# A change to a kernel

A Trainium2 kernel in Tile. Each change is traced through the code before it is run; then its result is given, and at the end why.

## The inputs

From the reference program:

~~~python
D_MODEL = 1024
BATCH = 1
SEQ = 1024
DEPTH = 2
GRID_W = 64
CTX_LEN = 256
D_MIX = D_MODEL
D_RET = D_MIX // 2
D_RWKV = D_MIX - D_RET
HEAD_DIM = 64
N_RET_HEADS = D_RET // HEAD_DIM
N_RWKV_HEADS = D_RWKV // HEAD_DIM
RET_CHUNK = 128
LORA_W = 64
LORA_A = 64
SHIFT_K = 3
D_SHIFT = 3 * D_RWKV + LORA_W + LORA_A
D_IN = 4 * D_RET + D_SHIFT + D_RWKV
ROPE_BASE = 10000.0
NORM_EPS = 1e-6
RWKV_GN_EPS = 64e-5
IN_SPLITS = [D_RET, 2 * D_RET, 3 * D_RET, 4 * D_RET, 4 * D_RET + D_SHIFT]
RWKV_SPLITS = [D_RWKV, 2 * D_RWKV, 3 * D_RWKV, 3 * D_RWKV + LORA_W]
kernel_name = 'hymba_retention_rwkv7_prefix_dit'
_drawn_inputs = setup_inputs
def setup_inputs(seed: int = 0) -> dict:
    key = jax.random.key(seed)
    ks = jax.random.split(key, 24)
    f32 = jnp.float32
    nrm = lambda k, shape, s: jax.random.normal(k, shape, f32) * s
    x = nrm(ks[0], (BATCH, SEQ, D_MODEL), 1.0)
    c = nrm(ks[1], (BATCH, D_MODEL), 1.0)
    ctx = nrm(ks[2], (BATCH, CTX_LEN, D_MODEL), 1.0)
    c_ctx = nrm(ks[3], (D_MODEL,), 1.0)
    norm_w = 1.0 + nrm(ks[4], (DEPTH, D_MODEL), 0.05)
    w_mod = nrm(ks[5], (DEPTH, D_MODEL, 3 * D_MODEL), 0.5 * D_MODEL ** -0.5)
    b_mod = nrm(ks[6], (DEPTH, 3 * D_MODEL), 0.02)
    w_in = nrm(ks[7], (DEPTH, D_MODEL, D_IN), D_MODEL ** -0.5)
    base_lg = jnp.asarray(np.log(1.0 - 2.0 ** (-5.0 - np.arange(N_RET_HEADS))).astype(np.float32))
    ret_log_gamma = base_lg * jnp.exp(nrm(ks[8], (DEPTH, 2, N_RET_HEADS), 0.1))
    ret_norm_w = 1.0 + nrm(ks[9], (DEPTH, D_RET), 0.05)
    base_shift = jnp.array([0.25, 0.5, 0.25], f32)[:, None]
    rwkv_shift_w = base_shift + nrm(ks[10], (DEPTH, SHIFT_K, D_SHIFT), 0.1)
    rwkv_w0 = jnp.linspace(-4.0, 1.0, D_RWKV, dtype=f32) + nrm(ks[11], (DEPTH, 2, D_RWKV), 0.2)
    rwkv_w2 = nrm(ks[12], (DEPTH, 2, LORA_W, D_RWKV), 0.5 * LORA_W ** -0.5)
    rwkv_a0 = nrm(ks[13], (DEPTH, 2, D_RWKV), 0.1)
    rwkv_a2 = nrm(ks[14], (DEPTH, 2, LORA_A, D_RWKV), 0.5 * LORA_A ** -0.5)
    rwkv_k_k = 0.85 + nrm(ks[15], (DEPTH, D_RWKV), 0.05)
    rwkv_k_a = 1.0 + nrm(ks[16], (DEPTH, D_RWKV), 0.05)
    rwkv_r_k = nrm(ks[17], (DEPTH, N_RWKV_HEADS, HEAD_DIM), 0.1)
    rwkv_ln_w = 1.0 + nrm(ks[18], (DEPTH, D_RWKV), 0.05)
    rwkv_ln_b = nrm(ks[19], (DEPTH, D_RWKV), 0.02)
    w_out = nrm(ks[20], (DEPTH, D_MIX, D_MODEL), D_MIX ** -0.5)
    final_norm_w = 1.0 + nrm(ks[21], (D_MODEL,), 0.05)
    return {'x': x, 'c': c, 'ctx': ctx, 'c_ctx': c_ctx, 'norm_w': norm_w, 'w_mod': w_mod,
            'b_mod': b_mod, 'w_in': w_in, 'ret_log_gamma': ret_log_gamma, 'ret_norm_w': ret_norm_w,
            'rwkv_shift_w': rwkv_shift_w, 'rwkv_w0': rwkv_w0, 'rwkv_w2': rwkv_w2, 'rwkv_a0': rwkv_a0,
            'rwkv_a2': rwkv_a2, 'rwkv_k_k': rwkv_k_k, 'rwkv_k_a': rwkv_k_a, 'rwkv_r_k': rwkv_r_k,
            'rwkv_ln_w': rwkv_ln_w, 'rwkv_ln_b': rwkv_ln_b, 'w_out': w_out, 'final_norm_w': final_norm_w}
def setup_inputs(seed=0):
    import zlib
    import numpy as np
    out = dict(_drawn_inputs(seed))
    spreads = {}
    factors = {'ret_norm_w': 5.714,
     'rwkv_w2': 3.35,
     'rwkv_a0': 6.0,
     'rwkv_k_k': 4.043,
     'rwkv_k_a': 2.911,
     'rwkv_ln_w': 5.803,
     'rwkv_ln_b': 8.0}
    for name, (base, spread) in spreads.items():
        noise = np.random.default_rng([zlib.crc32(name.encode()), seed]).standard_normal(out[name].shape)
        drawn = base * np.exp(spread * noise) if base else spread * noise
        out[name] = __import__('jax').numpy.asarray(drawn.astype(out[name].dtype))
    for name, factor in factors.items():
        out[name] = (out[name] * factor).astype(out[name].dtype)
    return out
~~~

## The kernel

This version passes the check below. Parts that the changes do not touch are left out, as marked.

~~~python
import itertools
import math
from contextlib import ExitStack
import numpy as np
import concourse.bass as bass
import concourse.tile as tile
from concourse import mybir
from concourse._compat import with_exitstack
F32 = mybir.dt.float32
F32R = mybir.dt.float32r
F16 = mybir.dt.float16
AF = mybir.ActivationFunctionType
ALU = mybir.AluOpType
AX = mybir.AxisListType
PSUM = bass.MemoryType.PSUM
DRAM = bass.MemoryType.DRAM
D = 1024
SEQ = 1024
CTX = 256
TOK = SEQ + CTX
NT = TOK // 128
DEPTH = 2
DH = 64
HALF = 512
NP = 4
GRID_W = 64
EPS = 1e-6
GN_EPS = 64e-5
C2 = 0.5 * math.exp(-0.5)
COL_Q, COL_K, COL_V, COL_G = 0, 512, 1024, 1536
COL_RW = 2048
COL_LORA = COL_RW + 1536
COL_GW = COL_RW + 1664
CHUNKS = [(0, 256), (256, 768), (768, 1280)]
CONV = [(0, 256, 0, 256), (256, 512, 256, 514), (512, 768, 511, 769), (768, 1024, 767, 1025), (1024, 1280, 1022, 1280)]
R_SHIFT, R_W0, R_A0, R_KA, R_KK, R_RK, R_LNW, R_LNB, R_RET = 0, 39, 47, 55, 59, 63, 67, 71, 75
N_ROWS = 79
LIVE = 3
LOOK = 2
def shape_constants():
# ... lines 41 to 43 left out
    m1 = np.zeros((128, 2, 128), np.float32)
# ... lines 45 to 52 left out
        same = (i[:, None] // (2 * b)) == (i[None] // (2 * b))
# ... lines 54 to 62 left out
    j = np.arange(128, dtype=np.float32)
    rel = j[None, :] - j[:, None]
    c["c_rel"] = np.stack([np.maximum(rel, 0), np.maximum(-rel, 0), 1.0 * (rel >= 0), 1.0 * (rel <= 0)], 1).astype(np.float32)
    c["c_qd"] = np.broadcast_to(np.stack([j + 1, 128 - j])[None], (128, 2, 128)).astype(np.float32).copy()
    c["c_kd"] = np.stack([127 - j, j], 1).astype(np.float32)
    nf = 16
    inv = (10000.0 ** (-np.arange(nf, dtype=np.float32) / nf)).astype(np.float32)
    t = np.arange(SEQ)
    cos = np.zeros((128, SEQ), np.float32)
    sin = np.zeros((128, SEQ), np.float32)
    for ch in range(128):
        e = ch % 64
        pos = (t // GRID_W if e < 32 else t % GRID_W).astype(np.float32)
        ang = (pos * inv[e % 16]).astype(np.float32)
        cos[ch] = np.cos(ang)
        sin[ch] = np.sin(ang) * (-1.0 if (e % 32) < 16 else 1.0)
# ... lines 79 to 81 left out
CONST_SHAPES = {k: v.shape for k, v in shape_constants().items()}
@with_exitstack
def hybrid_kernel(ctx: ExitStack, tc: tile.TileContext, a: dict, out: bass.AP, dbg: dict | None = None):
    nc = tc.nc
    dbg = dbg or {}
    ctx.enter_context(nc.allow_non_contiguous_dma(reason="strided slices"))
    const = ctx.enter_context(tc.tile_pool(name="const", bufs=1))
    lay = ctx.enter_context(tc.tile_pool(name="lay", bufs=1))
    hp = ctx.enter_context(tc.tile_pool(name="hp", bufs=1))
    wp = ctx.enter_context(tc.tile_pool(name="wp", bufs=1))
    pre = ctx.enter_context(tc.tile_pool(name="pre", bufs=1))
    psb = {}
    bufs_scan = dict(pj=2, m=2, inv=2, sq=2)
    bufs_dense = dict(pj=4, ch=2, sq=2)
    def banks(kind):
        if psb.get("kind") != kind:
            if psb:
                psb["cm"].__exit__(None, None, None)
            psb["cm"] = tc.tile_pool(name="ps", bufs=1, space=PSUM)
            psb["pool"] = psb["cm"].__enter__()
            psb["kind"] = kind
    def bank(tag, name):
        n = (bufs_scan if psb["kind"] == "scan" else bufs_dense)[tag]
        return psb["pool"].tile([128, 512], F32, tag=tag, name=name, bufs=n)
    banks("dense")
    ctx.callback(lambda: psb["cm"].__exit__(None, None, None))
    dram = ctx.enter_context(tc.tile_pool(name="dram", bufs=1, space=DRAM))
    def pj(name="pj"):
        return bank("pj", name)
    def pch(name="pch"):
        return bank("ch", name)
    def psq(name="psq"):
        return bank("sq", name)
    load = nc.sync.dma_start
    def behind(ins, first):
        tc.add_manual_dep(ins.ins, first.ins.name, mybir.DependencyInfo(mybir.DependencyClass.NoSync, mybir.DependencyReason.DATA),
                          reason="the first product of a bank clears its written bits")
    def cload(name, shape, dt=F32):
        t = const.tile(shape, F32, name=name)
        load(t, a[name])
        return t
    ident = cload("c_id", [128, 128])
    m1mask = cload("c_m1", [128, 2, 128])
    bones = cload("c_bo", [128, 128])
    kdix = cload("c_kd", [128, 2])
    id16 = const.tile([128, 64], F16, name="id16")
    lvm = const.tile([128, 2, 6, 64], F16, name="lvm")
    with tc.tile_pool(name="ctmp", bufs=1) as ctmp:
        lv32 = ctmp.tile([128, 768], F32, name="lv32")
        load(lv32, a["c_lv"])
        nc.vector.tensor_copy(lvm.rearrange("p d n t -> p (d n t)"), lv32)
        nc.vector.tensor_copy(id16[0:64], ident[0:64, 0:64])
        nc.vector.tensor_copy(id16[64:128], ident[64:128, 64:128])
    mhalf = const.tile([128, 1], F32, name="mhalf")
    nc.vector.memset(mhalf, -0.5)
    ones = const.tile([128, 64], F32, name="ones")
    nc.vector.memset(ones, 1.0)
    rowf = const.tile([128, 1], F32, name="rowf")
    nc.vector.memset(rowf, 1.0)
    nc.vector.memset(rowf[0:64], -0.5)
    bones2 = const.tile([128, 2], F32, name="bones2")
    nc.vector.tensor_copy(bones2, bones[:, 0:128:64])
    ring = {}
    at = {}
    def make_rings(sp):
        ring["cs"] = [sp.tile([128, 2, 2, 66], F32, name=f"cs{n}") for n in range(2)]
        ring["hi"] = [sp.tile([128, 2, 2, 128], F16, name=f"hib{n}") for n in range(2)]
        ring["wz"] = [sp.tile([128, 2, 2, 128], F32, name=f"wz{n}") for n in range(2)]
        for nm in ring:
            for t in ring[nm]:
                nc.gpsimd.memset(t, 0.0)
            at[nm] = 0
        at["lane"] = 0
    def turn(key):
        at[key] += 1
        return ring[key][(at[key] - 1) % len(ring[key])]
    def dscr(shape, name):
        return dram.tile(shape, F32, name=name)
# ... lines 160 to 166 left out
    def pow_mhalf(dst, src):
        n = 1
        for s in src.shape[1:]:
            n *= s
        m = mhalf
        if len(src.shape) == 2:
            b = m.to_broadcast([128, src.shape[1]])
        else:
            b = m.unsqueeze(2).to_broadcast([128, src.shape[1], src.shape[2]])
        nc.gpsimd.tensor_tensor(dst, src, b, ALU.pow)
    def adaln(pool):
        crow = pool.tile([16, 128], F32, name="crow")
        for k in range(8):
            load(crow[2 * k:2 * k + 1, :], a["c"][0:1, 128 * k:128 * k + 128])
            load(crow[2 * k + 1:2 * k + 2, :], a["c_ctx"][128 * k:128 * k + 128].unsqueeze(0))
        p = pj("pcT")
        nc.tensor.transpose(p[:, 0:16], crow, ident[0:16, 0:16])
        th = pool.tile([128, 16], F32, name="cth")
        nc.scalar.activation(th, p[:, 0:16], AF.Tanh, scale=0.5)
        sl = pool.tile([128, 16], F32, name="csl")
        nc.vector.scalar_tensor_tensor(sl, th, 1.0, p[:, 0:16], ALU.add, ALU.mult)
        nc.vector.tensor_scalar(sl, sl, 0.5, None, ALU.mult)
        for l in range(DEPTH):
            for half in range(2):
                c0 = half * 1536
                pt = [pj(f"pmod{n}") for n in range(3)]
                for k in range(8):
                    wm = pool.tile([128, 1536], F32, tag="wm", name="wm", bufs=3)
# ... lines 195 to 198 left out
                bm = pool.tile([2, 1536], F32, tag="bm", name="bm", bufs=2)
                load(bm, a["b_mod"][l:l + 1, c0:c0 + 1536].to_broadcast([2, 1536]))
                ms = pool.tile([2, 1536], F32, tag="ms", name="ms", bufs=2)
# ... lines 202 to 205 left out
    with tc.tile_pool(name="ada", bufs=1) as apool:
        adaln(apool)
    def w_block(src, c0, n=128):
        halves = []
        for hf in range(2):
            hi = wp.tile([128, 4, 128], F32R, tag="whi", name="whi", bufs=3)
            lo = wp.tile([128, 4, 128], F32R, tag="wlo", name="wlo", bufs=3)
            for qt in range(2):
                ks = slice(2 * qt, 2 * qt + 2)
                r0 = 512 * hf + 256 * qt
                raw = wp.tile([128, 2, 128], F32, tag="wraw", name="wraw", bufs=2)
                load(raw, src[r0:r0 + 256, c0:c0 + 128].rearrange("(k p) n -> p k n", p=128))
                nc.scalar.copy(hi[:, ks], raw)
                nc.gpsimd.tensor_tensor(lo[:, ks], raw, hi[:, ks].bitcast(F32), ALU.subtract)
            halves.append((hi, lo))
        return halves
    for l in range(DEPTH):
# ... lines 223 to 225 left out
        prow = lay.tile([N_ROWS, 128], F32, tag="prow", name="prow")
# ... lines 227 to 235 left out
        prm = lay.tile([128, N_ROWS], F32, tag="prm", name="prm")
        nc.vector.tensor_copy(prm, pp[:, 0:N_ROWS])
        hprm = lay.tile([128, 24], F32, tag="hprm", name="hprm")
        nc.vector.tensor_scalar(hprm[:, 0:20], prm[:, R_W0:R_W0 + 20], 0.5, None, ALU.mult)
        nc.vector.tensor_scalar(hprm[:, 20:24], prm[:, R_RET:R_RET + 4], 0.5, None, ALU.mult)
        ka2 = lay.tile([128, 4], F32, tag="ka2", name="ka2")
        nc.vector.tensor_scalar(ka2, prm[:, R_KA:R_KA + 4], -0.5, 1.0, ALU.mult, ALU.add)
        def shw(i, b):
            return prm[:, R_SHIFT + 13 * i + b:R_SHIFT + 13 * i + b + 1]
        def pcol(r, p):
            return prm[:, r + p:r + p + 1]
        def hw0(d, p):
            return hprm[:, 4 * d + p:4 * d + p + 1]
        def ha0(d, p):
            return hprm[:, 8 + 4 * d + p:8 + 4 * d + p + 1]
        def hka(p):
            return hprm[:, 16 + p:17 + p]
        def hret(p):
            return hprm[:, 20 + p:21 + p]
        h_hi = hp.tile([128, 8, TOK], F32R, tag="hhi", name="h_hi")
        h_lo = hp.tile([128, 8, TOK], F32R, tag="hlo", name="h_lo")
        with tc.tile_pool(name="ln", bufs=1) as ln:
            nwb = ln.tile([128, D], F32, name="nwb")
            load(nwb, a["norm_w"][l:l + 1, :].to_broadcast([128, D]))
            mods = {}
            for i, s in ((1, "c"), (0, "l")):
                shb = ln.tile([128, D], F32, name=f"shb{s}")
                scb = ln.tile([128, D], F32, name=f"scb{s}")
                load(shb, mod_d[l][i:i + 1, 0:D].to_broadcast([128, D]))
                load(scb, mod_d[l][i:i + 1, D:2 * D].to_broadcast([128, D]))
                nc.vector.scalar_tensor_tensor(scb, scb, 1.0, nwb, ALU.add, ALU.mult)
                mods[s] = (shb, scb)
            for tb in range(NT):
# ... lines 269 to 274 left out
                xt = ln.tile([128, D], F32, tag="xt", name="xt", bufs=2)
                load(xt, src)
                junk = ln.tile([128, D], F32, tag="junk", name="junk", bufs=2)
                ss = ln.tile([128, 1], F32, tag="ss", name="ss", bufs=3)
                nc.scalar.activation(junk, xt, AF.Square, accum_out=ss)
                rs = ln.tile([128, 1], F32, tag="rs", name="rs", bufs=3)
                nc.vector.tensor_scalar(ss, ss, 1.0 / D, EPS, ALU.mult, ALU.add)
                pow_mhalf(rs, ss)
                shb, scb = mods["c" if tb < 2 else "l"]
                hn = ln.tile([128, D], F32, tag="hn", name="hn", bufs=2)
                nc.vector.scalar_tensor_tensor(hn, xt, rs, scb, ALU.mult, ALU.mult)
                nc.vector.tensor_tensor(hn, hn, shb, ALU.add)
                for q in range(2):
                    p = pj("ptr")
                    for k in range(4):
                        kk = 4 * q + k
                        nc.tensor.transpose(p[:, 128 * k:128 * k + 128], hn[:, 128 * kk:128 * kk + 128], ident)
                    pv = p.rearrange("p (k t) -> p k t", k=4)
                    dh = h_hi[:, 4 * q:4 * q + 4, 128 * tb:128 * tb + 128]
                    nc.scalar.copy(dh, pv)
                    nc.vector.tensor_tensor(h_lo[:, 4 * q:4 * q + 4, 128 * tb:128 * tb + 128], pv,
                                            dh.bitcast(F32), ALU.subtract)
        def project(*args):
            for _ in project_steps(*args):
                pass
        def project_steps(c0, pieces, sink):
            halves = w_block(w_in, c0)
            for piece in pieces:
                t0, t1 = piece[0], piece[1]
                m0, m1 = piece[2:] if len(piece) == 4 else (t0, t1)
                p = pj("pproj")
                n = m1 - m0
                for hf in range(2):
                    hi, lo = halves[hf]
                    for k in range(4):
                        kk = 4 * hf + k
                        first, stop = kk == 0, kk == 7
                        nc.tensor.matmul(p[:, 0:n], hi[:, k, :], h_hi[:, kk, m0:m1], start=first, stop=False)
                        nc.tensor.matmul(p[:, 0:n], hi[:, k, :], h_lo[:, kk, m0:m1], start=False, stop=False)
                        nc.tensor.matmul(p[:, 0:n], lo[:, k, :], h_hi[:, kk, m0:m1], start=False, stop=stop)
                sink(p, m0, t0, t1)
                yield
        def conv(dst, p, m0, t0, t1, b):
            o, n = t0 - m0, t1 - t0
            a0 = 1 if t0 in (0, CTX) else 0
            a1 = 1 if t1 in (CTX, TOK) else 0
            nc.scalar.activation(dst, p[:, o:o + n], AF.Copy, scale=shw(1, b))
            nc.vector.scalar_tensor_tensor(dst[:, a0:n], p[:, o - 1 + a0:o + n - 1], shw(0, b), dst[:, a0:n], ALU.mult, ALU.add)
            nc.vector.scalar_tensor_tensor(dst[:, 0:n - a1], p[:, o + 1:o + n + 1 - a1], shw(2, b), dst[:, 0:n - a1],
                                           ALU.mult, ALU.add)
        def gate_sink(dst, pool):
            def sink(p, m0, t0, t1):
                n = t1 - t0
                th = pool.tile([128, 512], F32, tag="gth", name="gth", bufs=1)
                nc.scalar.activation(th[:, 0:n], p[:, 0:n], AF.Tanh, scale=0.5)
                nc.vector.scalar_tensor_tensor(dst[:, t0:t1], th[:, 0:n], 1.0, p[:, 0:n], ALU.add, ALU.mult)
            return sink
        out_tiles = list(range(2, NT)) if last else list(range(NT))
        def retention(rp, rpool, lgb, lgc, dmask, cs, sn, sbp):
            qt = rpool.tile([128, TOK], F32, tag="qt", name="qt")
            kt = pre.tile([128, TOK], F32, tag="pk", name="kt")
            vch = rpool.tile([128, TOK], F32, tag="vch", name="vch")
            vt = rpool.tile([128, NT, 128], F32, tag="vtk", name="vtk")
            gt = rpool.tile([128, TOK], F32, tag="gt", name="gt")
            def cp_sink(dst, scale):
                def sink(p, m0, t0, t1):
                    nc.scalar.activation(dst[:, t0:t1], p[:, 0:t1 - t0], AF.Copy, scale=scale)
                return sink
            def rope(x):
                for g in range(2):
                    sl = slice(CTX + 512 * g, CTX + 512 * g + 512)
                    tl = slice(512 * g, 512 * g + 512)
                    sw = rpool.tile([128, 512], F32, tag="rsw", name="rsw", bufs=1)
                    nc.vector.stream_shuffle(sw, x[:, sl], [(i + 16) % 32 for i in range(32)])
                    nc.gpsimd.tensor_tensor(sw, sw, sn[:, tl], ALU.mult)
                    nc.vector.tensor_tensor(x[:, sl], x[:, sl], cs[:, tl], ALU.mult)
                    nc.vector.tensor_tensor(x[:, sl], x[:, sl], sw, ALU.add)
# ... lines 352 to 363 left out
            qd = rpool.tile([128, 2, 128], F32, tag="qd", name="qd")
            kd = rpool.tile([128, 2, 2], F32, tag="kd", name="kd")
            cd = rpool.tile([128, 2], F32, tag="cd", name="cd")
# ... lines 367 to 372 left out
            for j in range(NT):
                pk = pch("pkt")
                nc.tensor.transpose(pk[:, 0:128], kt[:, 128 * j:128 * j + 128], ident)
                kk = rpool.tile([128, 2, 128], F32, tag="kkd", name="kkd", bufs=2)
# ... lines 377 to 385 left out
                incs = rpool.tile([128, 2, 64], F32, tag="incs", name="incs", bufs=NT)
# ... lines 387 to 403 left out
            for g in range(0, len(out_tiles), 2):
                js = out_tiles[g:g + 2]
                ob = rpool.tile([128, 2, 128], F32, tag="ob", name="ob", bufs=2)
                po = psq("po")
                for n, j in enumerate(js):
                    sl = slice(128 * j, 128 * j + 128)
                    qds = rpool.tile([128, 2, 128], F32, tag="qds", name="qds", bufs=2)
                    nc.gpsimd.tensor_tensor(qds, qt[:, sl].unsqueeze(1).to_broadcast([128, 2, 128]), qd, ALU.mult)
                    sm = rpool.tile([128, 256], F32, tag="smk", name="smk", bufs=2)
# ... lines 413 to 431 left out
                sq = rpool.tile([128, 4, 64], F32, tag="rsq", name="rsq", bufs=2)
                nc.scalar.activation(sq.rearrange("p g c -> p (g c)"), po[:, 0:256], AF.Square)
                st = rpool.tile([128, 4], F32, tag="rst", name="rst", bufs=2)
                nc.vector.tensor_reduce(st, sq, AX.X, ALU.add)
                nc.vector.tensor_scalar(st, st, 1.0 / DH, EPS, ALU.mult, ALU.add)
                rr = rpool.tile([128, 4], F32, tag="rrr", name="rrr", bufs=2)
# ... lines 438 to 443 left out
                mx = rpool.tile([128, 256], F32, tag="rmx", name="rmx", bufs=2)
# ... lines 445 to 447 left out
        with tc.tile_pool(name="ret", bufs=1) as rpool:
            inc_t = {}
            lgb = rpool.tile([128, 16], F32, name="lgb")
            load(lgb, a["ret_log_gamma"][l].rearrange("d h -> (d h)").unsqueeze(0).to_broadcast([128, 16]))
            lgc = rpool.tile([128, 8], F32, name="lgc")
            for h in range(2):
                nc.vector.tensor_copy(lgc[64 * h:64 * h + 64, :], lgb[64 * h:64 * h + 64, h:16:2])
            qdix = rpool.tile([128, 2, 128], F32, name="qdix")
            load(qdix, a["c_qd"])
            rel = rpool.tile([128, 4, 128], F32, name="rel")
            load(rel, a["c_rel"])
            dmask = rpool.tile([128, 1024], F32, name="dmask")
            for h in range(8):
                dm = dmask[:, 128 * h:128 * h + 128]
                t2 = rpool.tile([128, 2, 128], F32, tag="dmt", name="dmt", bufs=2)
# ... lines 463 to 466 left out
            cs = rpool.tile([128, SEQ], F32, name="cosb")
            sn = rpool.tile([128, SEQ], F32, name="sinb")
            load(cs, a["c_cos"])
            load(sn, a["c_sin"])
            sbp = [[rpool.tile([128, 128], F32, name=f"sbp{d}_{j}") for j in range(NT)] for d in range(2)]
# ... lines 472 to 476 left out
        la = pre.tile([128, TOK], F32, tag="la", name="la")
        def lsink(p, m0, t0, t1):
            conv(la[:, t0:t1], p, m0, t0, t1, 12)
            nc.scalar.activation(la[0:64, t0:t1], la[0:64, t0:t1], AF.Tanh)
        project(COL_LORA, CONV, lsink)
        def prestage(p):
            kt = pre.tile([128, TOK], F32, tag="pk", name="pk")
            rn = pre.tile([128, 20], F32, tag="rn", name="rn", bufs=2)
            def ksink(pp, m0, t0, t1):
                kc = kt[:, t0:t1]
                conv(kc, pp, m0, t0, t1, 4 + p)
                sq = pre.tile([128, 256], F32, tag="psq", name="psq", bufs=1)
                nc.scalar.activation(sq, kc, AF.Square, scale=pcol(R_KK, p))
                for j in range(2):
                    nc.tensor.matmul(pp[:, 264 + 2 * j:266 + 2 * j], sq[:, 128 * j:128 * j + 128], bones2, start=True, stop=True)
                i = t0 // 64
                nc.vector.tensor_scalar(rn[:, i:i + 4], pp[:, 264:268], 1e-24, None, ALU.max)
            def kappa():
                pow_mhalf(rn, rn)
                for t0 in range(0, TOK, 256):
# ... lines 497 to 503 left out
                    kp = pre.tile([128, 256], F32, tag="pkp", name="pkp", bufs=1)
# ... lines 505 to 507 left out
            def rsink(pp, m0, t0, t1):
                rc = pre.tile([128, 256], F32, tag="prc", name="prc", bufs=1)
                conv(rc, pp, m0, t0, t1, p)
                load(rkk_d[p][2][:, t0:t1], rc)
                nc.vector.scalar_tensor_tensor(kt[:, t0:t1], rc, pcol(R_RK, p), kt[:, t0:t1], ALU.mult, ALU.mult)
            def vsink(pp, m0, t0, t1):
                vc = pre.tile([128, 256], F32, tag="pvc", name="pvc", bufs=1)
# ... lines 515 to 517 left out
                vs = pre.tile([128, 256], F32, tag="pvs", name="vs", bufs=2)
# ... lines 519 to 530 left out
        def gates(p):
            def sink(pp, m0, t0, t1):
                gs = pre.tile([128, 256], F32, tag="gth", name="gs", bufs=2)
                th = pre.tile([128, 256], F32, tag="gth", name="gth", bufs=2)
                nc.scalar.activation(th, pp[:, 0:256], AF.Tanh, scale=0.5)
                nc.vector.scalar_tensor_tensor(gs, th, 1.0, pp[:, 0:256], ALU.add, ALU.mult)
                load(gat_d[p][:, t0:t1], gs)
            yield from project_steps(COL_GW + 128 * p, [(t, t + 256) for t in range(CTX if last else 0, TOK, 256)], sink)
        HR = [slice(0, 64), slice(64, 128)]
        orders = [list(range(NT)), [1, 0] + list(range(NT - 1, 1, -1))]
        def prep(sp, p, s, wz):
# ... lines 542 to 544 left out
            kkr = sp.tile([128, 3, 2, 2, 64], F32, tag="kkr", name="kkr", bufs=2)
            uv = sp.tile([128, 2, 2, 128], F32, tag="uv", name="uv", bufs=LIVE)
# ... lines 547 to 554 left out
            for w in range(2):
                for d in range(2):
                    lat = la[:, t0[d]:t0[d] + 128].rearrange("p (c t) -> p c t", c=2)
                    nc.tensor.matmul(pzv[:, w, :, d, :], wz[:, w, d, :], lat if d == 0 else lat[:, ::-1, :],
                                     start=True, stop=True)
            twt = sp.tile([128, 2, 2, 64], F32, tag="twt", name="twt", bufs=1)
            tat = sp.tile([128, 2, 2, 64], F32, tag="tat", name="tat", bufs=1)
# ... lines 562 to 566 left out
            for i in range(2):
                nc.vector.tensor_tensor_scan(cs[:, i, 0, 64:0:-1], ones[:, 0:64], twt[:, i, 0, ::-1], 0.0, ALU.add, ALU.add)
                nc.vector.tensor_tensor_scan(cs[:, i, 1, 1:65], ones[:, 0:64], twt[:, i, 1, :], 0.0, ALU.add, ALU.add)
            ep = sp.tile([128, 2, 2, 66], F32, tag="ep", name="ep", bufs=1)
            em = sp.tile([128, 2, 2, 66], F32, tag="em", name="em", bufs=1)
# ... lines 572 to 577 left out
            f = sp.tile([128, 2, 2], F32, tag="f", name="f", bufs=LIVE + 2)
            nc.gpsimd.tensor_copy(f, two(em)[:, :, 1:131:129])
            own = sp.tile([128, 2, 2, 128], F32, tag="own", name="own", bufs=LIVE)
            kx, kap, rx = kkr[:, 0], kkr[:, 1], kkr[:, 2]
            bk = sp.tile([128, 2, 2, 128], F32, tag="bk", name="bk", bufs=3)
            ke = sp.tile([128, 2, 128], F32, tag="ke", name="ke", bufs=1)
            km = sp.tile([128, 2, 128], F32, tag="km", name="km", bufs=1)
            nc.scalar.activation(km, two(tat), AF.Identity, bias=ka2[:, p:p + 1], scale=hka(p))
            nc.gpsimd.tensor_tensor(km, km, two(kx), ALU.mult)
            nc.vector.tensor_tensor(ke, two(kap), exc(em), ALU.mult)
            nc.vector.scalar_tensor_tensor(bk[:, :, :, 0:64], tat, 1.0, ke.rearrange("p i (d t) -> p i d t", d=2),
                                           ALU.add, ALU.mult)
            nc.vector.tensor_tensor(own[:, :, :, 64:128], kap, inc(ep), ALU.mult)
            if not skip_y:
                nc.gpsimd.tensor_tensor(own[:, :, :, 0:64], rx, exc(ep).rearrange("p i (d t) -> p i d t", d=2), ALU.mult)
            nc.vector.tensor_tensor(bk[:, :, :, 64:128], km.rearrange("p i (d t) -> p i d t", d=2),
                                    exc(em).rearrange("p i (d t) -> p i d t", d=2), ALU.mult)
            return dict(s=s, uv=uv, f=f, own=own, bk=bk, skip_y=skip_y)
        def prep2(sp, c):
            own, bk, skip_y = c["own"], c["bk"], c["skip_y"]
            q0 = 64 if skip_y else 0
            gq = sp.tile([128, 2, 2, 2, 128], F32, tag="gq", name="gq", bufs=LIVE)
            bt = sp.tile([128, 2, 2, 128], F32, tag="bt", name="bt", bufs=LIVE)
            quad = lambda t: t.rearrange("p (i d t) -> p i d t", i=2, d=2)
            for h in range(2):
                pm = quad(bank("m", "pm1"))
                for i in range(2):
                    for d in range(2):
                        nc.tensor.matmul(pm[:, i, d, q0:128], bk[HR[h], i, d, :], own[HR[h], i, d, q0:128],
                                         start=True, stop=True)
                for i in range(2):
                    nc.vector.tensor_tensor(gq[:, h, i, :, q0:128], pm[:, i, :, q0:128], m1mask[:, :, q0:128], ALU.mult)
            pt = quad(bank("m", "pbt"))
            for i in range(2):
                for d in range(2):
                    nc.tensor.transpose(pt[:, i, d, :], bk[:, i, d, :], ident)
            nc.scalar.activation(bt, pt, AF.Copy, scale=rowf)
            hi = turn("hi")
            idb = ident[0:64, 0:64].unsqueeze(1).unsqueeze(1).to_broadcast([64, 2, 2, 64])
            for h in range(2):
                nc.vector.tensor_tensor(hi[HR[h], :, :, 64 * h:64 * h + 64], gq[0:64, h, :, :, 64:128], idb, ALU.add)
            lane = at["lane"] = 1 - at["lane"]
            pc = bank("inv", "pinv")
            q = pc[:, 0:256].rearrange("p (i d t) -> p i d t", i=2, d=2)
            tzp = pc.rearrange("p (i d s t) -> p i d s t", i=2, d=2, s=2)
            ID = [(i, d) for i in range(2) for d in range(2)]
            idr = lambda t: t.rearrange("p i d t -> p (i d) t")
            tz = None
            for n in range(6):
                tzn = sp.tile([128, 2, 2, 2, 64], F16, tag=f"tz{lane}", name="tz", bufs=2)
                for i, d in ID:
                    nc.tensor.matmul(q[:, i, d, :], hi[:, i, d, :], id16 if n == 0 else tz[:, i, d, 0, :],
                                     start=True, stop=True)
                mk = lvm[:, :, n, :]
                if n == 0:
                    xx = tzn[:, :, :, 0, :]
                else:
                    xx = sp.tile([128, 2, 2, 64], F16, tag=f"xx{lane}", name="xx", bufs=1)
                nc.vector.tensor_tensor(xx, q, mk.unsqueeze(1).to_broadcast([128, 2, 2, 64]), ALU.mult)
                for i, d in ID:
                    for r in HR:
                        if n == 0:
                            nc.tensor.matmul(tzp[r, i, d, 1, :], xx[r, i, d, :], id16[r, :], start=True, stop=True)
                        else:
                            nc.tensor.matmul(tzp[r, i, d, 0, :], tz[r, i, d, 1, :], xx[r, i, d, :], start=True, stop=True)
                            nc.tensor.matmul(tzp[r, i, d, 1, :], xx[r, i, d, :], tz[r, i, d, 1, :], start=True, stop=True)
                if n == 0:
                    nc.scalar.copy(tzn[:, :, :, 1, :], tzp[:, :, :, 1, :])
                else:
                    nc.scalar.copy(tzn.rearrange("p i d s t -> p (i d s t)"), pc)
                tz = tzn
            it = sp.tile([128, 2, 2, 64], F16, tag="it", name="it", bufs=1)
            nc.gpsimd.tensor_tensor(idr(it), id16.unsqueeze(1).to_broadcast([128, 4, 64]),
                                    tz[:, :, :, 0, :].rearrange("p i d t -> p (i d) t"), ALU.subtract)
            t32 = sp.tile([64, 2, 2, 2, 64], F32, tag="t32", name="t32", bufs=1)
            for h in range(2):
                nc.gpsimd.tensor_copy(t32[:, h], tz[HR[h], :, :, 0, :])
            for i, d in ID:
                for h in range(2):
                    nc.tensor.matmul(q[HR[h], i, d, :], gq[0:64, h, i, d, 64:128], t32[:, h, i, d, :], start=True, stop=True)
            e = sp.tile([128, 2, 2, 64], F16, tag="e", name="e", bufs=1)
            nc.vector.scalar_tensor_tensor(e, q, -1.0, it, ALU.mult, ALU.add)
            for i, d in ID:
                for r in HR:
                    nc.tensor.matmul(q[r, i, d, :], e[r, i, d, :], tz[r, i, d, 1, :], start=True, stop=True)
            z1 = sp.tile([128, 2, 2, 64], F16, tag="z1", name="z1", bufs=1)
            nc.vector.tensor_tensor(z1, q, tz[:, :, :, 1, :], ALU.add)
            for i, d in ID:
                for r in HR:
                    nc.tensor.matmul(q[r, i, d, :], e[r, i, d, :], z1[r, i, d, :], start=True, stop=True)
            z2 = sp.tile([128, 2, 2, 64], F32, tag="z2", name="z2", bufs=LIVE)
            nc.vector.tensor_tensor(z2, q, tz[:, :, :, 1, :], ALU.add)
            c.update(gq=gq, bt=bt, z2=z2)
        def seq(sp, cur, nxt, st, ys):
            s, uv, gq, bt, z2, own = cur["s"], cur["uv"], cur["gq"], cur["bt"], cur["z2"], cur["own"]
            if s == 0:
                st = sp.tile([128, 2, 64], F32, tag="st", name="st", bufs=3)
                nc.gpsimd.memset(st, 0.0)
            for i in range(2):
                pq = bank("sq", "pseq").rearrange("p (k d t) -> p k d t", k=4, d=2)
                first = []
                for h in range(2):
                    for d in range(2):
                        wm = nc.tensor.matmul(pq[HR[h], 0, d, :], gq[:, h, i, d, 64:128], uv[:, i, d, 64 * h:64 * h + 64],
                                              start=(d == 0), stop=False, skip_group_check=True)
                        if d == 0:
                            first.append(wm)
                        else:
                            behind(wm, first[h])
                def more(k, h, d, lhs, rhs, stop=False):
                    rm = nc.tensor.matmul(pq[HR[h], k, d, :], lhs, rhs, start=False, stop=stop, skip_group_check=True)
                    behind(rm, first[h])
                for d in range(2):
                    for h in range(2):
                        more(0, h, d, own[HR[h], i, d, 64:128], st[HR[h], d, :], True)
                w = sp.tile([128, 2, 64], F32, tag="w", name="w", bufs=2)
                nc.scalar.copy(w, pq[:, 0])
                for d in range(2):
                    for h in range(2):
                        more(1, h, d, z2[HR[h], i, d, :], w[HR[h], d, :], True)
                nf = cur["f"][:, 1, :] if i == 0 else (nxt["f"][:, 0, :] if nxt is not None else None)
                for d in range(2):
                    for h in range(2):
                        if nf is not None:
                            more(2, h, d, ident[HR[h], HR[h]], st[HR[h], d, :])
                        if not cur["skip_y"]:
                            more(3, h, d, own[HR[h], i, d, 0:64], st[HR[h], d, :])
                nc.scalar.copy(uv[0:64, i, :, 0:64], pq[0:64, 1])
                nc.vector.tensor_copy(uv[0:64, i, :, 64:128], pq[64:128, 1])
                for d in range(2):
                    for h in range(2):
                        if nf is not None:
                            more(2, h, d, bt[:, i, d, 64 * h:64 * h + 64], uv[:, i, d, 64 * h:64 * h + 64], True)
                for d in range(2):
                    for h in range(2):
                        if not cur["skip_y"]:
                            more(3, h, d, gq[:, h, i, d, 0:64], uv[:, i, d, 64 * h:64 * h + 64], True)
                if nf is not None:
                    st = sp.tile([128, 2, 64], F32, tag="st", name="st", bufs=3)
                    nc.vector.tensor_tensor(st, pq[:, 2], nf.unsqueeze(2).to_broadcast([128, 2, 64]), ALU.mult)
                if not cur["skip_y"]:
                    for d in range(2):
                        m, c = orders[d][s], (i if d == 0 else 1 - i)
                        if (m, c) in ys:
                            nc.vector.tensor_tensor(ys[m][:, c, :], pq[:, 3, d, :], ys[m][:, c, :], ALU.add)
                        else:
                            if m not in ys:
                                ys[m] = sp.tile([128, 2, 64], F32, tag="ym", name="ym", bufs=12)
                            nc.scalar.copy(ys[m][:, c, :], pq[:, 3, d, :])
                        ys[(m, c)] = True
            return st
        def readout(sp, p, j0, j1, ys):
            yc = sp.tile([128, 2, 2, 64], F32, tag="yc", name="yc", bufs=1)
            sm = sp.tile([128, 2, 2], F32, tag="gsm", name="gsm", bufs=2)
            for n, j in enumerate((j0, j1)):
                nc.vector.tensor_reduce(sm[:, n, :], ys[j], AX.X, ALU.add)
            nc.vector.tensor_scalar(sm, sm, -1.0 / DH, None, ALU.mult)
            for n, j in enumerate((j0, j1)):
                nc.vector.tensor_tensor(yc[:, n], ys[j], sm[:, n, :].unsqueeze(2).to_broadcast([128, 2, 64]), ALU.add)
            sq = sp.tile([128, 4, 64], F32, tag="gsq", name="gsq", bufs=1)
            ycf = yc.rearrange("p n c v -> p (n c) v")
            nc.scalar.activation(sq, ycf, AF.Square)
            st = sp.tile([128, 4], F32, tag="gst", name="gst", bufs=2)
            nc.vector.tensor_reduce(st, sq, AX.X, ALU.add)
            nc.vector.tensor_scalar(st, st, 1.0 / DH, GN_EPS, ALU.mult, ALU.add)
            rr = sp.tile([128, 4], F32, tag="grr", name="grr", bufs=2)
            pow_mhalf(rr, st)
            nc.vector.tensor_tensor(ycf, ycf, rr.unsqueeze(2).to_broadcast([128, 4, 64]), ALU.mult)
            pt = pj("pyt")
            for n in range(2):
                for c in range(2):
                    for r in HR:
                        nc.tensor.matmul(pt[r, 128 * n + 64 * c:128 * n + 64 * c + 64], yc[r, n, c, :], ident[r, r],
                                         start=True, stop=True)
            bo = sp.tile([128, 2, 128], F32, tag="bo", name="bo", bufs=1)
            gt = sp.tile([128, 2, 128], F32, tag="gt", name="gt", bufs=1)
            js = slice(j0, j1 + 1, j1 - j0)
            tv = lambda t: t.rearrange("p (j t) -> p j t", t=128)[:, js, :]
            load(bo, tv(bon_d[p]))
            load(gt, tv(gat_d[p]))
            yb = sp.tile([128, 2, 128], F32, tag="yb", name="yb", bufs=1)
            nc.scalar.activation(yb.rearrange("p n t -> p (n t)"), pt[:, 0:256], AF.Identity,
                                 bias=pcol(R_LNB, p), scale=pcol(R_LNW, p))
            nc.vector.tensor_tensor(yb, yb, bo, ALU.add)
            nc.vector.scalar_tensor_tensor(yb, yb, 0.5, gt, ALU.mult, ALU.mult)
            load(tv(mix_d[4 + p]), yb)
        def features(p):
            yield from prestage(p)
        for _ in features(0):
            pass
        banks("scan")
        with tc.tile_pool(name="scan", bufs=1) as sp:
            make_rings(sp)
            stages = {}
            wzs = {}
            def ahead(g):
                p, s = divmod(g, NT)
                if p < NP:
                    if s == 0:
                        wzs[p] = turn("wz")
                        for i in range(2):
                            load(wzs[p][HR[i], i, :, :],
                                 a["rwkv_a2" if i else "rwkv_w2"][l][:, :, 128 * p:128 * p + 128].rearrange("d k n -> k d n"))
                    stages[g] = prep(sp, p, s, wzs[p])
                if 0 <= g - 1 < NP * NT:
                    prep2(sp, stages[g - 1])
            for g in range(LOOK + 1):
                ahead(g)
            for p in range(NP):
                fill = features(p + 1) if p + 1 < NP else iter(())
                n_fill, left = 20, 20
                st, ys = None, {}
                for s in range(NT):
                    g = p * NT + s
                    if s == NT - LOOK - 1:
                        for _ in fill:
                            pass
                    st = seq(sp, stages.pop(g), stages.get(g + 1) if s + 1 < NT else None, st, ys)
                    ahead(g + LOOK + 1)
                    want = n_fill * (NT - LOOK - 1 - 1 - s) // (NT - LOOK - 1)
                    while left > want:
                        next(fill, None)
                        left -= 1
                    if s == 1 and not last:
                        readout(sp, p, 0, 1, ys)
                    if s >= 6:
                        readout(sp, p, 11 - s, s, ys)
        if f"mix{l}" in dbg:
            for b in range(8):
                load(dbg[f"mix{l}"][128 * b:128 * b + 128, :] if not last else dbg[f"mix{l}"][128 * b:128 * b + 128, CTX:],
                     mix_d[b] if not last else mix_d[b][:, CTX:])
        banks("dense")
        with tc.tile_pool(name="op", bufs=1) as op:
            who = hp.tile([128, 8, D], F32R, tag="hhi", name="who")
            wlo = hp.tile([128, 8, D], F32R, tag="hlo", name="wlo")
            for k in range(8):
                raw = op.tile([128, D], F32, tag="mt", name="oraw", bufs=2)
                load(raw, a["w_out"][l, 128 * k:128 * k + 128, :])
                nc.scalar.copy(who[:, k, :], raw)
                nc.vector.tensor_tensor(wlo[:, k, :], raw, who[:, k, :].bitcast(F32), ALU.subtract)
            gates = {}
            for i, s in ((1, "c"), (0, "l")):
                if i == 1 and last:
                    continue
                g = op.tile([128, D], F32, tag=f"gate{s}", name=f"gate{s}")
                load(g, mod_d[l][i:i + 1, 2 * D:3 * D].to_broadcast([128, D]))
                gates[s] = g
            if last:
                fw = op.tile([128, D], F32, tag="gatec", name="fw")
                load(fw, a["final_norm_w"].unsqueeze(0).to_broadcast([128, D]))
            for tb in out_tiles:
                mt = op.tile([128, 8, 128], F32, tag="mt", name="mt", bufs=2)
                for b in range(8):
                    load(mt[:, b, :], mix_d[b][:, 128 * tb:128 * tb + 128])
                mh = op.tile([128, 8, 128], F32R, tag="mh", name="mh", bufs=2)
                ml = op.tile([128, 8, 128], F32R, tag="ml", name="ml", bufs=2)
                nc.scalar.copy(mh, mt)
                nc.vector.tensor_tensor(ml, mt, mh.bitcast(F32), ALU.subtract)
                if l > 0:
# ... lines 837 to 841 left out
                xt = op.tile([128, D], F32, tag="oxt", name="oxt", bufs=2)
                load(xt, src)
                g = gates["c" if tb < 2 else "l"]
                xo = op.tile([128, D], F32, tag="oxo", name="oxo", bufs=2)
# ... lines 846 to 856 left out
                else:
                    ss = op.tile([128, 1], F32, tag="oss", name="oss", bufs=2)
                    rs = op.tile([128, 1], F32, tag="ors", name="ors", bufs=2)
# ... lines 860 to 864 left out
_INS = ['x', 'c', 'ctx', 'c_ctx', 'norm_w', 'w_mod', 'b_mod', 'w_in', 'ret_log_gamma', 'ret_norm_w',
        'rwkv_shift_w', 'rwkv_w0', 'rwkv_w2', 'rwkv_a0', 'rwkv_a2', 'rwkv_k_k', 'rwkv_k_a', 'rwkv_r_k',
        'rwkv_ln_w', 'rwkv_ln_b', 'w_out', 'final_norm_w']
_OUTS = [((1, SEQ, D), 'float32')]
def kernel(**inputs):
# ... lines 870 to 880 left out
    for key, arr in arrays.items():
        args[key[3:-5]] = nc.dram_tensor(key, arr.shape, _mybir.dt.from_np(arr.dtype), kind="ExternalInput").ap()
    outs = []
    for i, (shape, dtype) in enumerate(_OUTS):
        dt = _mybir.dt.from_np(_np.dtype(dtype))
        outs.append(nc.dram_tensor(f"out_{i}_dram", shape, dt, kind="ExternalOutput").ap())
# ... lines 887 to 892 left out
~~~

## The check

Each version is built for the chip and then run in the instruction-level simulator with its race detector on. The run must end, and the outputs must be finite and agree with the reference within bounds. A version can fail by a data race, a semaphore race, a deadlock, NaN or inf, wrong values, a read of memory that it has not written, or a refusal by the build. The simulator fills memory that was never written with NaN and refuses most reads of bytes that still belong to an earlier tile. Tile gives a tile its slot at its first write; tiles of one tag take their slots in the order in which the code first writes them, while other ready work may be reordered; a deadlock over slots is found when the kernel is built.

## Change 1, to the kernel above

~~~diff
--- before.py
+++ after.py
@@ -91,7 +91,7 @@
     wp = ctx.enter_context(tc.tile_pool(name="wp", bufs=1))
     pre = ctx.enter_context(tc.tile_pool(name="pre", bufs=1))
     psb = {}
-    bufs_scan = dict(pj=2, m=2, inv=2, sq=2)
+    bufs_scan = dict(pj=1, m=2, inv=3, sq=2)
     bufs_dense = dict(pj=4, ch=2, sq=2)
     def banks(kind):
         if psb.get("kind") != kind:
@@ -116,6 +116,9 @@
     def behind(ins, first):
         tc.add_manual_dep(ins.ins, first.ins.name, mybir.DependencyInfo(mybir.DependencyClass.NoSync, mybir.DependencyReason.DATA),
                           reason="the first product of a bank clears its written bits")
+    def after(ins, other):
+        tc.add_manual_dep(ins.ins, other.ins.name, mybir.DependencyInfo(mybir.DependencyClass.NoSync, mybir.DependencyReason.DATA),
+                          reason="spreads dense products over the scan's steps")
     def cload(name, shape, dt=F32):
         t = const.tile(shape, F32, name=name)
         load(t, a[name])
@@ -145,7 +148,7 @@
     at = {}
     def make_rings(sp):
         ring["cs"] = [sp.tile([128, 2, 2, 66], F32, name=f"cs{n}") for n in range(2)]
-        ring["hi"] = [sp.tile([128, 2, 2, 128], F16, name=f"hib{n}") for n in range(2)]
+        ring["hi"] = [sp.tile([128, 2, 2, 128], F16, name=f"hib{n}") for n in range(3)]
         ring["wz"] = [sp.tile([128, 2, 2, 128], F32, name=f"wz{n}") for n in range(2)]
         for nm in ring:
             for t in ring[nm]:
@@ -297,6 +300,7 @@
         def project(*args):
             for _ in project_steps(*args):
                 pass
+        anchor = []
         def project_steps(c0, pieces, sink):
             halves = w_block(w_in, c0)
             for piece in pieces:
@@ -309,7 +313,9 @@
                     for k in range(4):
                         kk = 4 * hf + k
                         first, stop = kk == 0, kk == 7
-                        nc.tensor.matmul(p[:, 0:n], hi[:, k, :], h_hi[:, kk, m0:m1], start=first, stop=False)
+                        ins = nc.tensor.matmul(p[:, 0:n], hi[:, k, :], h_hi[:, kk, m0:m1], start=first, stop=False)
+                        if first and anchor:
+                            after(ins, anchor[-1])
                         nc.tensor.matmul(p[:, 0:n], hi[:, k, :], h_lo[:, kk, m0:m1], start=False, stop=False)
                         nc.tensor.matmul(p[:, 0:n], lo[:, k, :], h_hi[:, kk, m0:m1], start=False, stop=stop)
                 sink(p, m0, t0, t1)
@@ -579,7 +585,7 @@
             nc.gpsimd.tensor_copy(f, two(em)[:, :, 1:131:129])
             own = sp.tile([128, 2, 2, 128], F32, tag="own", name="own", bufs=LIVE)
             kx, kap, rx = kkr[:, 0], kkr[:, 1], kkr[:, 2]
-            bk = sp.tile([128, 2, 2, 128], F32, tag="bk", name="bk", bufs=3)
+            bk = sp.tile([128, 2, 2, 128], F32, tag="bk", name="bk", bufs=2)
             ke = sp.tile([128, 2, 128], F32, tag="ke", name="ke", bufs=1)
             km = sp.tile([128, 2, 128], F32, tag="km", name="km", bufs=1)
             nc.scalar.activation(km, two(tat), AF.Identity, bias=ka2[:, p:p + 1], scale=hka(p))
@@ -616,7 +622,7 @@
             idb = ident[0:64, 0:64].unsqueeze(1).unsqueeze(1).to_broadcast([64, 2, 2, 64])
             for h in range(2):
                 nc.vector.tensor_tensor(hi[HR[h], :, :, 64 * h:64 * h + 64], gq[0:64, h, :, :, 64:128], idb, ALU.add)
-            lane = at["lane"] = 1 - at["lane"]
+            lane = at["lane"] = (at["lane"] + 1) % 3
             pc = bank("inv", "pinv")
             q = pc[:, 0:256].rearrange("p (i d t) -> p i d t", i=2, d=2)
             tzp = pc.rearrange("p (i d s t) -> p i d s t", i=2, d=2, s=2)
@@ -646,17 +652,25 @@
                 else:
                     nc.scalar.copy(tzn.rearrange("p i d s t -> p (i d s t)"), pc)
                 tz = tzn
-            it = sp.tile([128, 2, 2, 64], F16, tag="it", name="it", bufs=1)
-            nc.gpsimd.tensor_tensor(idr(it), id16.unsqueeze(1).to_broadcast([128, 4, 64]),
-                                    tz[:, :, :, 0, :].rearrange("p i d t -> p (i d) t"), ALU.subtract)
             t32 = sp.tile([64, 2, 2, 2, 64], F32, tag="t32", name="t32", bufs=1)
-            for h in range(2):
-                nc.gpsimd.tensor_copy(t32[:, h], tz[HR[h], :, :, 0, :])
+            nc.scalar.copy(t32[:, 0], tz[HR[0], :, :, 0, :])
+            nc.vector.tensor_copy(t32[:, 1], tz[HR[1], :, :, 0, :])
+            first = {}
             for i, d in ID:
                 for h in range(2):
-                    nc.tensor.matmul(q[HR[h], i, d, :], gq[0:64, h, i, d, 64:128], t32[:, h, i, d, :], start=True, stop=True)
+                    tm = nc.tensor.matmul(q[HR[h], i, d, :], id16[HR[h]], tz[HR[h], i, d, 0, :], start=h not in first,
+                                          stop=False, skip_group_check=True)
+                    if h in first:
+                        behind(tm, first[h])
+                    first.setdefault(h, tm)
+            for i, d in ID:
+                for h in range(2):
+                    tm = nc.tensor.matmul(q[HR[h], i, d, :], gq[0:64, h, i, d, 64:128], t32[:, h, i, d, :], start=False,
+                                          stop=True, skip_group_check=True)
+                    behind(tm, first[h])
             e = sp.tile([128, 2, 2, 64], F16, tag="e", name="e", bufs=1)
-            nc.vector.scalar_tensor_tensor(e, q, -1.0, it, ALU.mult, ALU.add)
+            nc.vector.scalar_tensor_tensor(idr(e), idr(q), -1.0, id16.unsqueeze(1).to_broadcast([128, 4, 64]),
+                                           ALU.mult, ALU.add)
             for i, d in ID:
                 for r in HR:
                     nc.tensor.matmul(q[r, i, d, :], e[r, i, d, :], tz[r, i, d, 1, :], start=True, stop=True)
@@ -668,7 +682,7 @@
             z2 = sp.tile([128, 2, 2, 64], F32, tag="z2", name="z2", bufs=LIVE)
             nc.vector.tensor_tensor(z2, q, tz[:, :, :, 1, :], ALU.add)
             c.update(gq=gq, bt=bt, z2=z2)
-        def seq(sp, cur, nxt, st, ys):
+        def seq(sp, cur, nxt, st, ys, marks):
             s, uv, gq, bt, z2, own = cur["s"], cur["uv"], cur["gq"], cur["bt"], cur["z2"], cur["own"]
             if s == 0:
                 st = sp.tile([128, 2, 64], F32, tag="st", name="st", bufs=3)
@@ -684,6 +698,7 @@
                             first.append(wm)
                         else:
                             behind(wm, first[h])
+                marks.append(first[0])
                 def more(k, h, d, lhs, rhs, stop=False):
                     rm = nc.tensor.matmul(pq[HR[h], k, d, :], lhs, rhs, start=False, stop=stop, skip_group_check=True)
                     behind(rm, first[h])
@@ -792,12 +807,16 @@
                     if s == NT - LOOK - 1:
                         for _ in fill:
                             pass
-                    st = seq(sp, stages.pop(g), stages.get(g + 1) if s + 1 < NT else None, st, ys)
+                    marks = []
+                    st = seq(sp, stages.pop(g), stages.get(g + 1) if s + 1 < NT else None, st, ys, marks)
                     ahead(g + LOOK + 1)
-                    want = n_fill * (NT - LOOK - 1 - 1 - s) // (NT - LOOK - 1)
-                    while left > want:
+                    want = n_fill * (NT - LOOK - 2 - s) // (NT - LOOK - 1)
+                    n_now = max(left - want, 0)
+                    for j in range(n_now):
+                        anchor[:] = [marks[2 * j // n_now]]
                         next(fill, None)
                         left -= 1
+                    anchor.clear()
                     if s == 1 and not last:
                         readout(sp, p, 0, 1, ys)
                     if s >= 6:
~~~

### Trace

1. The hunks, in order.
 - `bufs_scan` becomes pj=1, m=2, inv=3, sq=2 (PSUM tags of the scan phase).
 - `after` is new: a NoSync edge, like `behind`.
 - The `hi` ring goes from 2 to 3 tiles.
 - `anchor = []` is added per layer, and `project_steps` gives the first matmul of a piece an edge to `anchor[-1]`.
 - Tag `bk` goes from 3 to 2 slots.
 - `lane` cycles modulo 3, so tags `tz0..2` and `xx0..2` exist.
 - `it` is removed. `t32` is written by ScalarE and VectorE. `q` receives an identity product plus the `gq` product as one accumulation. `e` is formed from `q` and `id16`.
 - `seq` takes `marks` and appends `first[0]`.
 - The driver loop makes `marks`, sets `anchor`, and runs `n_now` fills.

2. PSUM count. 1+2+3+2 = 8 tiles of [128, 512] fp32, 2 KiB each, so 8 banks. The PSUM page gives 8 banks per partition. It fits exactly, as 2+2+2+2 did.

3. One `pj` slot: can two pj tiles be live at once? `project_steps` takes `p`, runs 24 matmuls, calls `sink(p, ...)`, then yields; no later line touches `p`. `ksink` writes its norms into `pp[:, 264:268]`, so it needs no second pj tile. `rsink` and `gates` read only `pp`. `readout` takes `pt = pj("pyt")`, writes eight products, and reads it once into `yb`. It is called after the fills, and no generator is suspended in mid-piece. Parts of `vsink`, `kappa` and `prep` (the origin of `pzv`) are left out, so any pj use there is not judged. On the printed lines of the scan phase each pj tile ends before the next starts.

4. The `bk` slots. `ahead(g)` calls `prep(g)`, which writes bk(g), then `prep2(g-1)`, which reads bk(g-1). At g=0 bk(0) takes one slot. At g=1 bk(1) takes the other and `prep2(0)` reads bk(0). At g=2 bk(2) needs the slot of bk(0), whose readers, the `pm` products and the `pt` transposes, all stand in `ahead(1)`. The same holds at g=20 and at g=39. Does `seq` hold bk? Its unpacking is `s, uv, gq, bt, z2, own`, with `f` and `skip_y` besides. The dict entry `bk` is read only in `prep2`. Two slots suffice.

5. Ring and lanes. `turn("hi")` indexes modulo `len(ring[key])`, now 3. `make_rings` zeroes every ring tile, and `prep2` rewrites only the two diagonal 64-column blocks, so off-diagonal zeros remain in the third tile too. `at["lane"]` starts at 0, giving 1, 2, 0, 1. Each lane tag has bufs=2 for `tz`. Within one `prep2`, tz(n+1) needs tz(n) only, and the last `tz` is read until `z2`, before that lane's next call. SBUF change per partition: hi +1024, tz +2048, xx +512, it −512, bk −2048, giving +1024 bytes. The total cannot be formed from the printed lines.

6. The new `t32` writes. `nc.scalar.copy(t32[:, 0], tz[HR[0], :, :, 0, :])` has both shapes [64, 2, 2, 64]. `nc.vector.tensor_copy(t32[:, 1], tz[HR[1], ...])` reads partitions 64–127 and writes 0–63, one input only, so the two-input quadrant condition does not arise. Both are SBUF fp16 to fp32. The halves are disjoint, and Tile orders the reading matmuls after both. bufs=1 makes the next call's write wait for those reads.

7. The accumulation in `q`. `ID` order is (0,0), (0,1), (1,0), (1,1), with h=0 then h=1. `start=h not in first` gives True at (0,0,h=0) and (0,0,h=1), False for the other six. The start for h=0 clears the bits of the whole bank in quadrants 0 and 1, and that for h=1 clears those in quadrants 2 and 3. The Trainium skill's PSUM page gives this zero region: bank by written quadrants. The following three per h carry `behind(tm, first[h])`, find clear bits and overwrite. The eight `gq` products have start=False and the same edge. Suspicion: could a `gq` product for (i,d) precede the identity product for the same (i,d), since the edge names only `first[h]`? After the clear the first arrival overwrites and the second adds; the sum is the same either way. Not a fault.

8. What precedes the start. The bank still held the n=5 data, read by `nc.scalar.copy(tzn..., pc)`. The identity product takes `tz`, which is that copy's output, so the clear cannot come before the read. Columns 256–511 keep stale data that nobody reads again.

9. Operands. `id16[HR[h]]` is [64, 64], filled from `ident[64:128, 64:128]` for the upper half, so it is an identity in both. `tz[HR[h], i, d, 0, :]` is fp16, and starts on the same partitions. The `gq`/`t32` pair is fp32, both at partition 0. For h=1 the identity product uses rows 64–127 and the `gq` product rows 0–63, both writing partitions 64–127 of one bank. The PSUM page warns that two TensorE writes from different row tiles into one bank and quadrant can collide. Does the code separate them? The last identity product (1,1,h=1) is followed by (0,0,h=0) on rows 0–63, then (0,0,h=1); no wait stands between, unless one comes from `t32`. The warning concerns concurrent row tiles on silicon. Another page states that MATMULs start and complete in program order, but that alone does not rule out overlap. The check is run in the simulator, and whether it models this is not shown. This remains open as a risk.

10. Arithmetic of `e`. Formerly it was −gq·t32 + (I − tz). Now `q` = tz + gq·t32 and e = −q + I. These are equal, and the identity product leaves fp16 values exact, with one rounding fewer. `idr(q)` is [128, 4, 64] contiguous in PSUM, and `id16` broadcast is [128, 4, 64] in SBUF: one PSUM input, output fp16 in SBUF. Legal. The later `start=True` products into `q` wait for this read of all of `q`.

11. `marks` and `anchor`. `seq` appends once per i, so `marks` has 2 entries. `n_now` at s=0: want = 20*6//7 = 17, three fills, indices 0, 0, 1. At s=3: want 8, left 11, three fills. At s=6: want 0, left 2, two fills, indices 0 and 1. At s=7: want = −20//7 = −3, left 0, three calls on an exhausted generator, for which `next(fill, None)` returns None. No index reaches 2. The bulk drain at s=7 precedes the loop, when `anchor` is already cleared. For the last p, `iter(())` is harmless. Retention and LORA projections see an empty list.

12. Could these edges deadlock with one pj slot? Each edge goes from a matmul of `seq(s)`, already written in the code, to a later project matmul. A readout of step s takes pj after those fills; the next step's fills come after it. No printed line makes `seq(s)` depend on a fill of the same step, and slot order matches code order. Every printed wait points backwards, so no cycle closes.

13. Weighing. No certain fault appears in the printed lines. The riskiest new access is the shared accumulation in `q`; its values are closed by `behind(tm, first[h])`. Ranked behind it are the row-tile adjacency of step 9, a possible bank conflict, and the unseen pj users with one slot. The forecast is that the version passes.

Verdict before the run: it passes the check (chance of passing: 73 in 100).

### Result

The version failed with a data race.

~~~text
PsumBankConflict: PSUM bank conflict (core 0): PE WRITE(pinv_5097) and the earlier PE WRITE(pinv_5097) both use PSUM bank 2, partitions 64-95, and nothing orders them: the earlier instruction is PE instruction #2908 and engine PE is only synchronized with PE instructions through #2867. PSUM collision: two Tensor Engine matmuls from different row tiles (stationary operands at SBUF partitions 64 and 0, tiling mode 64x64) write the same PSUM bank quadrant (partitions 64-127 and 64-127) without ordering. The PE array runs different row tiles of one tiling mode concurrently; on trn2 this is NRT error 1004 (PSUM_COLLISION) at 4 or more fp32 columns per matmul and silently wrong sums at 1-2 columns.
Prior Instruction I-5243 :  PE Matmult out=[dt.float32@pinv_5097_set+32960:[[512, 64], [1, 64]]] in=[dt.float16@tz_5209_set+33152:[[512, 64], [1, 64]], dt.float16@id16_83_set+4096:[[64, 64], [1, 64]]] start_tensor_calc=False stop_tensor_calc=False tile_size=(64, 64) tile_position=(64, 64) ldweights=False 
Current Instruction I-5245 :  PE Matmult wait:S[DVE_49]>=663 out=[dt.float32@pinv_5097_set+32768:[[512, 64], [1, 64]]] in=[dt.float32@t32_5233_set+256:[[512, 64], [1, 64]], dt.float32@gq_5073_set+576:[[1024, 64], [1, 64]]] start_tensor_calc=False stop_tensor_calc=True tile_size=(64, 64) tile_position=(0, 64) 
~~~

## Trying a fix

Step 9 found this. The wait on DVE_49 covers PE only through #2867, not #2908. Both products must use one row tile; `t32` already holds `tz` there.

~~~diff
--- before.py
+++ after.py
@@ -659,5 +659,5 @@
             for i, d in ID:
                 for h in range(2):
-                    tm = nc.tensor.matmul(q[HR[h], i, d, :], id16[HR[h]], tz[HR[h], i, d, 0, :], start=h not in first,
+                    tm = nc.tensor.matmul(q[HR[h], i, d, :], ident[0:64, 0:64], t32[:, h, i, d, :], start=h not in first,
                                           stop=False, skip_group_check=True)
                     if h in first:
~~~

Both products of a half now read partitions 0-63, so no two row tiles meet in the accumulation. The n=5 writes from rows 64-127 are finished first, because `t32` is made from the copy that read them. The fp32 copy of fp16 values keeps the sum the same, and no slot or byte is added. What remains is a second fault hidden behind the first, perhaps in the single `pj` slot; that weighs moderately. Chance of passing: 86 in 100.

The patched version passed the check.

The run confirms that the patch cures the fault in the simulator; the patched version was not run on a chip. The identity products now read `t32`, so they give up their freedom to run beside the ScalarE and VectorE copies that fill it. One reading in the cause goes too far: the message says "engine PE is only synchronized with PE instructions through #2867" and does not credit DVE_49 with that reach. "Both products must use one row tile" is also stricter than the rule: a real wait between the two row tiles would serve as well.

## Why change 1 failed

The PSUM page decides the case: different row tiles of one tiling mode may not write one bank and quadrant unordered. Before the change the `gq` products followed no identity products, and their wait for `t32` also followed the bank's copy into `tz`. The same fault is possible on trn2: for such pairs the page measured error 1004 at 4 or more fp32 columns per matmul, and these have 64; this kernel was not run there.

The trace in hindsight. Step 9 reached the real pair, cited the right warning, and left it as "This remains open as a risk". Its own proviso, "unless one comes from `t32`", could be tested: `nc.scalar.copy(t32[:, 0], ...)` and `nc.vector.tensor_copy(t32[:, 1], ...)` read only `tz`, so a wait for them reaches back before the identity products and covers none of them. In the patched version the identity products come after that wait too, and on the same row tile.

Step 9 also excused the pair because the simulator's rule was "not shown", although the check runs a race detector and counts a data race as a failure. Step 7's "Not a fault" settled the values only. Step 13 rightly let `behind(tm, first[h])` close the values of the new accumulation, but that says nothing of the row tiles: the edge is of class NoSync, and it names only the first product of each half, never the last. Step 13's "No certain fault appears in the printed lines" was false, since step 9 had the unordered pair in hand; the row-tile pair should have been ranked first. The recount of steps 2, 5 and 11 agrees with the code.

To carry over. When products are added to a PSUM bank, whether or not they accumulate, list each product's stationary start partition beside its output partitions. Two different row tiles of one tiling mode on one bank and quadrant need a real wait or an explicit drain between them; a NoSync edge, or a wait on data made before the first of them, does not serve.
